# A change to a kernel

A Trainium2 kernel in raw Bass. Each change is traced through the code before it is run; then its result is given, and at the end why.

## The inputs

From the reference program:

~~~python
D_MODEL = 1024
BATCH = 1
SEQ = 512
DEPTH = 2
DEC_BATCH = 1
DEC_SEQ = 32
PAST_LEN = 256
CHUNK = 64
QBLK = 128
RBLK = 16
N_AB = (DEPTH + 1) // 2
N_CD = DEPTH // 2
A_HEADS = 4
A_DK = 128
A_DV = 128
B_HEADS = 4
B_DK = 64
B_DV = 128
B_GATE_RANK = 16
B_GATE_NORM = 16.0
C_HEADS = 8
C_HD = 64
D_HEADS = 8
D_KV_HEADS = 2
D_HD = 64
IDX_HEADS = 4
IDX_DIM = 64
IDX_TOPK_MAX = 256
IDX_SCALE = (IDX_DIM ** -0.5) * (IDX_HEADS ** -0.5)
FFN_HIDDEN = ((8 * D_MODEL // 3 + 255) // 256) * 256
AB_SIZES = (A_HEADS * A_DK, A_HEADS * A_DK, A_HEADS * A_DV, A_HEADS * A_DV,
            B_HEADS * B_DK, B_HEADS * B_DK, B_HEADS * B_DV, B_HEADS * B_DV, B_GATE_RANK)
AB_IN = sum(AB_SIZES)
AB_MIX = A_HEADS * A_DV + B_HEADS * B_DV
CD_SIZES = (C_HEADS * C_HD, C_HEADS * C_HD, C_HEADS * C_HD, C_HEADS,
            D_HEADS * D_HD, D_KV_HEADS * D_HD, D_KV_HEADS * D_HD, IDX_HEADS * IDX_DIM, IDX_DIM, IDX_HEADS)
CD_IN = sum(CD_SIZES)
F32 = jnp.float32
def setup_inputs(seed: int = 0) -> dict:
    key = jax.random.key(seed)
    ks = iter(jax.random.split(key, 32))
    def nrm(shape, scale=1.0, offset=0.0):
        return offset + scale * jax.random.normal(next(ks), shape, dtype=F32)
    return {
        'x_prompt': nrm((BATCH, SEQ, D_MODEL)),
        'x_sample': nrm((DEC_BATCH, DEC_SEQ, D_MODEL)),
        'state_hgrn': nrm((N_AB, DEC_BATCH, A_HEADS, A_DK, A_DV), 0.5),
        'state_gla': nrm((N_AB, DEC_BATCH, B_HEADS, B_DK, B_DV), 1.0),
        'cache_fox_k': nrm((N_CD, DEC_BATCH, PAST_LEN, C_HEADS, C_HD)),
        'cache_fox_v': nrm((N_CD, DEC_BATCH, PAST_LEN, C_HEADS, C_HD)),
        'cache_fox_logf': jax.nn.log_sigmoid(nrm((N_CD, DEC_BATCH, PAST_LEN, C_HEADS), 0.5, 2.0)),
        'cache_dsa_k': nrm((N_CD, DEC_BATCH, PAST_LEN, D_KV_HEADS, D_HD)),
        'cache_dsa_v': nrm((N_CD, DEC_BATCH, PAST_LEN, D_KV_HEADS, D_HD)),
        'cache_dsa_ik': nrm((N_CD, DEC_BATCH, PAST_LEN, IDX_DIM)),
        'norm_mix': nrm((DEPTH, D_MODEL), 0.05, 1.0),
        'norm_ffn': nrm((DEPTH, D_MODEL), 0.05, 1.0),
        'norm_final': nrm((D_MODEL,), 0.05, 1.0),
        'ab_w_in': nrm((N_AB, D_MODEL, AB_IN), D_MODEL ** -0.5),
        'ab_w_out': nrm((N_AB, AB_MIX, D_MODEL), AB_MIX ** -0.5),
        'hgrn_lb_logits': nrm((N_AB + 1, A_HEADS * A_DK), 0.5),
        'hgrn_gnorm': nrm((N_AB, A_DV), 0.05, 1.0),
        'gla_w_gk': nrm((N_AB, B_GATE_RANK, B_HEADS * B_DK), B_GATE_RANK ** -0.5),
        'gla_b_gk': nrm((N_AB, B_HEADS * B_DK), 0.1),
        'gla_gnorm': nrm((N_AB, B_DV), 0.05, 1.0),
        'cd_w_in': nrm((N_CD, D_MODEL, CD_IN), D_MODEL ** -0.5),
        'cd_w_out': nrm((N_CD, CD_MIX, D_MODEL), CD_MIX ** -0.5),
        'fox_f_bias': nrm((N_CD, C_HEADS), 0.1, 2.0),
        'ffn_w_in': nrm((DEPTH, D_MODEL, 2 * FFN_HIDDEN), D_MODEL ** -0.5),
        'ffn_w_out': nrm((DEPTH, FFN_HIDDEN, D_MODEL), FFN_HIDDEN ** -0.5),
    }
def setup_inputs(seed=0):
    import zlib
    import numpy as np
    out = dict(_drawn_inputs(seed))
    spreads = {}
    factors = {}
    for name, (base, spread) in spreads.items():
        noise = np.random.default_rng([zlib.crc32(name.encode()), seed]).standard_normal(out[name].shape)
        drawn = base * np.exp(spread * noise) if base else spread * noise
        out[name] = __import__('jax').numpy.asarray(drawn.astype(out[name].dtype))
    for name, factor in factors.items():
        out[name] = (out[name] * factor).astype(out[name].dtype)
    return out
~~~

## The kernel

This version passes the check below. Parts that the changes do not touch are left out, as marked.

~~~python
from contextlib import ExitStack
import concourse.bass as bass
from concourse import mybir
ALU = mybir.AluOpType
ACT = mybir.ActivationFunctionType
F32 = mybir.dt.float32
F32R = mybir.dt.float32r
BF16 = mybir.dt.bfloat16
U32 = mybir.dt.uint32
AX_X = mybir.AxisListType.X
P = 128
SLOTS = 4
# ... lines 13 to 15 left out
        self.eng, self.sem, self.n = eng, sem, 0
# ... lines 17 to 23 left out
def build(nc, I, O):
    D = I["x_prompt"].shape[2]
    TP = I["x_prompt"].shape[1]
    TS = I["x_sample"].shape[1]
    T = TP + TS
    KT = D // P
    NT = TP // P
    HALF = T // 2
    AH, ADK, ADV = I["state_hgrn"].shape[2:]
    BH, BDK, BDV = I["state_gla"].shape[2:]
    PAST, CH, HD = I["cache_fox_k"].shape[2:]
    DKV = I["cache_dsa_k"].shape[3]
    IDX = I["cache_dsa_ik"].shape[3]
    RANK = I["gla_w_gk"].shape[1]
# ... lines 38 to 40 left out
    BLK = 32
    MID = BLK // 2 - 1
    NB = TP // BLK
# ... lines 44 to 70 left out
    OFG = DKV * HD + 4 * IDX + IDX + 4
    TBW = OFG + CH
# ... lines 73 to 82 left out
    C_LR = len(plan)
    plan.append(cols(w_ab, 0, KT, BLR, RANK))
    order = [("x", k) for k in range(KT)] + [0, C_LR]
# ... lines 86 to 102 left out
    C_BV = len(plan)
# ... lines 104 to 110 left out
        for e, c0 in enumerate([AG + i * P] if kind == "a" else [BG + 2 * i * P, BG + (2 * i + 1) * P]):
# ... lines 112 to 126 left out
    C_M1 = len(plan)
# ... lines 128 to 130 left out
    C_CK = [len(plan) + t for t in range(4)]
    for t in range(4):
        plan.append(cols(w_cd, 0, KT, CK + t * P, P))
    C_CQ = []
    for t in range(4):
        if t == 2:
            C_CV = len(plan)
# ... lines 138 to 147 left out
    for m in range(KT):
        ch = [(whole, (KT, P), slice(0, 4), w_cdo[0:4 * P, m * P:(m + 1) * P].rearrange("(k p) n -> p k n", p=P))]
        for g in range(2):
            r0 = 4 * P + g * 4 * HD
            ch.append((slice(g * HD, g * HD + HD), (KT, P), slice(4, 8),
                       w_cdo[r0:r0 + 4 * HD, m * P:(m + 1) * P].rearrange("(k p) n -> p k n", p=HD)))
# ... lines 154 to 157 left out
    landed = []
    use = [0] * SLOTS
    for c, ch in enumerate(plan):
        use[c % SLOTS] += 16 * len(ch)
        landed.append(use[c % SLOTS])
    order += [c for c in range(C_O0, C_END) if not (C_M1 < c < C_M1 + 4 or C_CV < c < C_CV + 4)]
    order.insert(order.index(C_M1) + 1, "norm")
    jof = {key: j for j, key in enumerate(order)}
    for c0 in (0, C_BV, C_M1, C_CV):
        for c in range(c0 + 1, c0 + 4):
            jof[c] = jof[c0]
    with ExitStack() as ctx:
        def sb(name, shape, dt=F32):
            return ctx.enter_context(nc.sbuf_tensor(name, shape, dt))
        sems = {}
        def sem(name):
            if name not in sems:
                sems[name] = ctx.enter_context(nc.semaphore(name))
            return sems[name]
        xT = sb("xT", [P, KT, T])
        xh, xl = sb("x_hi", [P, KT, T], F32R), sb("x_lo", [P, KT, T], F32R)
# ... lines 179 to 189 stand in the diff
        used = [0]
        def area(n):
            used[0] += n
            assert used[0] <= AR, used[0]
            return arena[:, used[0] - n:used[0]]
        raw_landed = [sem(f"raw_landed{s}") for s in range(SLOTS)]
        hi_done, lo_done, chunk_done = sem("hi_done"), sem("lo_done"), sem("chunk_done")
        job_done = sem("job_done")
        pair_free = [sem("pair_free0"), sem("pair_free1")]
# ... lines 199 to 204 stand in the diff
        o_hi, o_lo = sem("o_hi"), sem("o_lo")
        x_turned, y_turned, y_ready = sem("x_turned"), sem("y_turned"), sem("y_ready")
        s_out = sem("s_out")
# ... lines 208 to 240 left out
        def wait_freed(eng, c, it=0):
            eng.wait_ge(frees(c), jof[c] // 2 + 1 + 2 * it)
# ... lines 243 to 255 left out
        rst = area((NB + 1) * ADV).rearrange("p (n v) -> p n v", n=NB + 1)
        t1, t2, t3, t4 = (area(T) for _ in range(4))
        osb, osq = area(T), area(T)
        lrT = rstd[0:RANK, :]
        m0_only = sb("m0_only", [P, BH * BDK + P + T // 2])[:, :]
        wgk = m0_only[0:RANK, 0:BH * BDK]
        matt = m0_only[:, BH * BDK:BH * BDK + P]
        smask = m0_only[:, BH * BDK + P:BH * BDK + P + T // 2].bitcast(BF16)
        cm = small[:, 1:25]
# ... lines 265 to 271 stand in the diff
        r_kt, r_ktm, r_att, r_attm, r_w, r_r, r_intra, r_o, r_ors, r_tm, r_ot, m0_out = (sem(n) for n in (
            "keys_turned", "keys_copied", "att_done", "att_masked", "update_done", "state_done", "intra_done", "o_done",
            "o_rstd", "o_normed", "o_turned", "m0_out"))
        rss = [small[:, 101 + 5 * e:106 + 5 * e] for e in range(2)]
        def unit(u):
            kind, i = units[u]
            if kind == "a":
                return kind, i, [(0, P, i * ADV, i)], s0h[:, i, :]
            return kind, i, [(e * BDK, BDK, (AH + 2 * i + e) * ADV, AH + 2 * i + e) for e in range(2)], s0g[:, i, :]
# ... lines 281 to 322 left out
        SW = TBW - DKV * HD
        stage = x_area[:, PAST + 3 * T:PAST + 3 * T + (NT + 1) * SW].rearrange("p (i n) -> p i n", i=NT + 1)
        at = PAST + 3 * T + (NT + 1) * SW
# ... lines 326 to 330 left out
        nmx, psums, rec = (small[:, 9 + 8 * n:17 + 8 * n].rearrange("p (r j) -> p r j", j=2) for n in range(3))
        fb = small[:, 49:49 + CH]
        s_m1in, s_m1c, c_turned, c_out, m1_out = (sem(n) for n in ("m1_in", "m1_const", "cache_turned", "cache_taken", "m1_out"))
        tb_out, i_turned, i_out, lf_biased, lf_abs, lf_ready, lf_turned, lf_out, cp_done = (sem(n) for n in (
            "tb_taken", "idx_turned", "idx_taken", "lf_biased", "lf_abs", "lf_ready", "lf_turned", "lf_taken", "cp_done"))
        sc_done, sc_relu, sc_acc, cv_out, k_turned, k_taken = (sem(n) for n in (
            "score_done", "score_relu", "score_added", "cv_taken", "k_turned", "k_taken"))
        at_m, at_l, at_mx, at_e, at_r, at_p, at_t, at_v, at_h, at_o = (sem(n) for n in (
            "att_masks", "att_logits", "att_max", "att_exp", "att_rec", "att_probs", "att_turned", "att_values",
# ... lines 340 to 345 stand in the diff
        NX = len(groups)
        NS = NX // 2
        pairs_end = [6 * (t + 1) - 1 for t in range(4)] + [NX - 1]
        block = ctx.enter_context(nc.Block())
        @block.sync
        def _(sp):
            def load(c, it=0, at=None):
                if c >= SLOTS or not isinstance(it, int):
                    sp.wait_ge(lo_done, c - SLOTS + 1 + 4 * it)
                for parts, shape, sub, src in plan[c]:
                    v = raw[parts, c % SLOTS, 0:shape[0] * shape[1]].rearrange("p (k n) -> p k n", k=shape[0])
                    v = v[:, sub, :] if isinstance(sub, slice) else v[:, sub[0], sub[1]]
                    sp.dma_start(v, src if at is None else at).then_inc(raw_landed[c % SLOTS], 16)
# ... lines 359 to 392 left out
            sp.dma_start(fb, I["fox_f_bias"][0:1, :].broadcast_to([P, CH])).then_inc(s_m1in, 16)
# ... lines 394 to 405 left out
        def _(pool):
# ... lines 407 to 418 left out
            for t in (ident, identb):
                pool.affine_select(out=t[:, :], in_=t[:, :], compare_op=ALU.not_equal, fill=1.0, base=0,
                                   pattern=[[-1, P]], channel_multiplier=1).then_inc(s_const, 1)
            pool.memset(eps_c, EPS).then_inc(s_const, 1)
            def lo(c, it=0):
                pool.wait_ge(hi_done, c + 1 + 4 * it)
                s = c % SLOTS
                pool.tensor_tensor(wl[:, s, :], raw[:, s, :], wh[:, s, :].bitcast(F32), ALU.subtract).then_inc(lo_done, 1)
# ... lines 427 to 434 left out
            pool.memset(smask[:, 0:T:BLK], 0.0).then_inc(s_m0c, 1)
# ... lines 436 to 457 left out
            for c in range(C_M1, C_O1 + LEAD):
                lo(c)
                if c - LEAD in C_CK + C_CQ:
# ... lines 461 to 463 left out
                    pool.tensor_tensor(tile, tile, rstd[:, :], ALU.mult).then_inc(k_scaled, 1)
# ... lines 465 to 469 left out
        def _(act):
            ch = Chain(act, act_s)
            def hi(c, it=0):
                if isinstance(it, int) and c >= C_END:
                    return
                s = c % SLOTS
                act.wait_ge(raw_landed[s], landed[c] + 16 * it)
# ... lines 477 to 482 stand in the diff
                    if k >= 3:
                        act.wait_ge(s_acc, k - 2)
                    act.activation(acc if k == 0 else sq2[:, k % 2, :], xT[:, k, :], ACT.Square).then_inc(s_sq, 1)
                rms(0)
                for k in range(KT):
                    act.wait_ge(s_nt, k + 1)
                    act.activation(xh[:, k, :], ntmp[:, k % NR, :], ACT.Copy).then_inc(s_nh, 1)
            def rms(n, b=6):
                act.wait_ge(s_ss, n + 1)
                act.wait_ge(s_const, 3)
                if n < 4:
                    ch.link(act.activation(two(rstd), ps[:, b:b + 2, 0:HALF], ACT.Ln, bias=eps_c, scale=1.0 / D))
                    act.activation(rstd, rstd, ACT.Exp, scale=-0.5).then_inc(s_rs, 1)
                if n in (2, 4):
# ... lines 497 to 499 left out
                    ins.then_inc(frees("norm") if n == 2 else s_rt, 1)
                    if n == 4:
                        return
                    wait_freed(act, "norm")
# ... lines 504 to 507 left out
            def next_x(n, c0, m):
                wait_freed(act, c0 + m)
                if n < 4:
                    act.activation(xh[:, m, :], xT[:, m, :], ACT.Copy, scale=pc(norm_names[n], m)).then_inc(s_nh, 1)
# ... lines 512 to 514 left out
            def ffn_part(l, cb, itp, hx, n, last=False):
                with act.Fori(0, n // 2) as i:
                    it = itp + i
                    for k in range(4):
# ... lines 519 to 522 left out
                        else:
                            wait_freed(act, cb + k, it)
                            act.activation(oh[:, bass.ds(i * 2 + k // 2, 1), :], fh[:, k // 2:k // 2 + 1, :],
                                           ACT.Copy).then_inc(f_hi, 1)
# ... lines 527 to 534 left out
            def ffn(l):
                with act.Fori(0, 2) as part:
                    ffn_part(l, C_F[l], part * 6, part * PART, PART)
# ... lines 538 to 544 stand in the diff
                    hi(hp[0])
                    hp[0] += 1
            def key_gates(u):
# ... lines 548 to 551 left out
                if kind == "a":
# ... lines 553 to 555 left out
                    act.activation(t2, t2, ACT.Ln).then_inc(u_act, 1)
                else:
                    act.wait_ge(gk_done, i + 1)
                    ch.link(act.activation(two(t1), pair(("gk", u)), ACT.Abs, bias=pc("bgk", i)))
                    ch.link(act.activation(t1, t1, ACT.Exp, scale=-1.0))
                    act.activation(t1, t1, ACT.Ln, bias=ones[:, 0:1]).then_inc(u_act, 1)
            def decays(u):
                kind, a0, d0 = units[u][0], UA[u], UD[u]
# ... lines 564 to 570 stand in the diff
            def query_gate(u):
                ahead(c_query[u])
                if units[u][0] == "a":
                    wait_done(act, c_query[u])
                    act.activation(two(t4), pair(c_query[u]), ACT.Sigmoid).then_inc(u_act, 1)
            def out_gate(u, e):
                c = c_gates[u][e]
                ahead(c)
                act.activation(small[:, 111:112], eps_c, ACT.Sigmoid)
# ... lines 580 to 582 left out
            def turned_keys(u):
# ... lines 584 to 589 left out
                act.activation(ktm[0:TS, NT, :], ps[0:TS, 5, 2 * P:3 * P], ACT.Copy).then_inc(r_ktm, 1)
            def states(u):
                kind, i, hs, s0 = unit(u)
                act.wait_ge(state_final, 2 * (u + 1))
                for ko, kz, vc, hd in hs:
                    for out, n in (("p_", NB - 1), ("s_", NB)):
                        dst = O[out + "hgrn"][0, 0, hd] if kind == "a" else O[out + "gla"][0, 0, hd - AH]
                        act.dma_start(dst, rst[ko:ko + kz, n, :]).then_inc(m0_out, 16)
            def head_out(u, e):
# ... lines 599 to 607 left out
                for m, i0, i1 in token_tiles:
                    r = rss[e][0:m, i0:i1]
                    ins = act.activation(r, r, ACT.Sqrt, bias=eps_c[0:m], scale=1.0 / ADV)
                ins.then_inc(r_ors, 1)
            def head_hi(u, e):
# ... lines 613 to 624 stand in the diff
            take_values(0, 0)
            ahead(C_LR)
            wait_done(act, C_LR)
            jl = 2 * (jof[C_LR] % 2)
            act.activation(two(lrT), ps[0:RANK, jl:jl + 2, 0:HALF], ACT.Copy).then_inc(frees(C_LR), 1)
# ... lines 630 to 632 left out
            take_values(C_BV, AH * ADV)
# ... lines 634 to 656 left out
            def take(c, dst, scale=1.0):
                ahead(c)
                wait_done(act, c)
                act.activation(dst.rearrange("p (h t) -> p h t", h=2), pair(c), ACT.Copy, scale=scale).then_inc(frees(c), 1)
            def relus(n):
                m = P if n < 3 else TS
                for h in range(4):
# ... lines 664 to 666 left out
                    act.activation(relu[0:m, h, 0:nks[n]], ps[0:m, 4 + h, 0:nks[n]], ACT.Relu, scale=1.0 / 16.0).then_inc(sc_relu, 1)
# ... lines 668 to 675 left out
            def take_keys(dst, n, base):
                for i in range(NT + 1):
                    m = P if i < NT else TS
                    act.wait_ge(k_turned, base + i + 1)
                    act.activation(dst[0:m, i, 0:n], ps[0:m, 4 + i % 4, 0:n], ACT.Copy).then_inc(k_taken, 1)
                act.wait_ge(k_taken, base + NT + 1)
            def attention(dsa):
                X0, PX = NX * dsa, 5 * dsa
                def exps(x):
                    act.wait_ge(at_mx, X0 + x + 1)
                    if x >= 4:
                        act.wait_ge(at_t, X0 + x - 3)
# ... lines 688 to 691 left out
                def copy_turned(s):
                    x = 2 * s
                    act.wait_ge(at_t, X0 + x + 1)
                    if s >= 1:
                        act.wait_ge(at_v, X0 + x - 1)
                    tiles = groups[x][1]
                    b = ps[:, x % 6, :]
                    if tiles is None:
                        act.activation(pt[0][:, 0:2 * P], b[:, 0:2 * P], ACT.Copy)
                        act.activation(pt[0][0:TS, 2 * P:3 * P], b[0:TS, 2 * P:3 * P], ACT.Copy).then_inc(at_c[0], 1)
                    else:
                        n = tiles[-1][1] + tiles[-1][2]
                        act.activation(pt[0][:, 0:n], b[:, 0:n], ACT.Copy).then_inc(at_c[0], 1)
                def outputs(x):
                    pi = pairs_end.index(x)
                    act.wait_ge(at_v, X0 + x + 1)
                    b = ps[:, 6 + (PX + pi) % 2, :]
                    if pi < 4:
                        act.activation(oh[:, 4 * dsa + pi, 0:TP], b, ACT.Copy).then_inc(at_h, 1)
                    else:
                        act.activation(oh[:, 4 * dsa:4 * dsa + 4, TP:T], b[:, 0:4 * TS].rearrange("p (t n) -> p t n", t=4), ACT.Copy)\
# ... lines 713 to 715 left out
                for s in range(NS + 1):
                    if s < NS:
                        copy_turned(s)
                    if 2 * s - 1 in pairs_end:
                        outputs(2 * s - 1)
# ... lines 721 to 733 stand in the diff
            act.wait_ge(lf_biased, 2)
            for n, (m, i0, i1) in enumerate(token_tiles):
                a_ = lf_a[0:m, i0:i1]
                ch.link(act.activation(a_, lf_z[0:m, i0:i1], ACT.Abs))
                ch.link(act.activation(a_, a_, ACT.Exp, scale=-1.0))
# ... lines 739 to 741 left out
            take(C_CK[0], kT[:, 0])
            act.wait_ge(lf_ready, 2)
            out_tm("fox_logf", lft)
            for r, parts in enumerate([[(0, 0, P, iqT[:, 0]), (1, 0, P, iqT[:, 1])], [(0, 0, IDX, ikT), (1, IDX, P, ikT)]]):
                act.wait_ge(i_turned, r + 1)
                if r == 1:
                    act.wait_ge(lf_turned, 1)
                    for n0, b, o, m in ((0, 4, 2 * P, 2 * P), (2 * P, 6, 2 * P, 2 * P), (TP + PAST, 5, 2 * P + TS, TS)):
                        act.activation(lf[:, n0:n0 + m], ps[0:CH, b, o:o + m], ACT.Copy).then_inc(lf_out, 1)
                for n, p0, p1, dst in parts:
                    for b, n0, n1 in split:
                        act.activation(dst[p0:p1, n0:n1], ps[p0:p1, 4 + 2 * n + b, 0:n1 - n0], ACT.Copy).then_inc(i_out, 1)
                take(C_CK[r + 1], kT[:, r + 1])
            relus(0)
            take(C_CK[3], kT[:, 3])
            relus(1)
            act.wait_ge(cp_done, 1)
            take(C_CQ[0], qT[:, 0], 1.0 / 8.0)
            relus(2)
            take(C_CQ[1], qT[:, 1], 1.0 / 8.0)
            relus(3)
            for c in range(C_CV, C_CV + 4):
# ... lines 764 to 771 stand in the diff
            out_tm("fox_v", cv)
            take(C_CQ[2], qT[:, 2], 1.0 / 8.0)
            take(C_CQ[3], qT[:, 3], 1.0 / 8.0)
            act.wait_ge(m1_out, 16 * 8)
            take_keys(k_out, CH * HD, 0)
# ... lines 777 to 794 left out
        def _(pe):
# ... lines 796 to 799 left out
            def job(c, xs, it=0, n=KT, M=P, ready=None, ks=None, begin=True, end=True):
                if begin:
                    pe.wait_ge(lo_done, c + 1 + 4 * it)
                    wait_pair(jof[c], 2 * it)
                s, b = c % SLOTS, 2 * (jof[c] % 2)
                ks = ks or list(range(n))
                for k in ks:
                    if ready is not None:
                        ready(k)
                    for a, (w, x) in enumerate(PASSES):
                        for h in range(2):
                            mm = pe.matmul(ps[0:M, b + h, 0:HALF], w[:, s, k * M:(k + 1) * M],
                                           xs[x][:, k, h * HALF:(h + 1) * HALF],
                                           start=(begin and k == ks[0] and a == 0), stop=(end and k == ks[-1] and a == 2))
                if end:
                    mm.then_inc(chunk_done, 1)
            pe.wait_ge(s_const, 3)
            pe.wait_ge(s_in, 16 * (NT + 1))
            for k in range(KT):
# ... lines 819 to 822 left out
                pe.transpose(ps[:, b + 1, 0:TS], xs_in[:, k * P:(k + 1) * P], ident[0:TS, 0:TS]).then_inc(x_turned, 1)
            def first_norm():
                pe.wait_ge(s_par, 16 * len(rows))
                pe.transpose(ps[:, 5, 0:NPR], par_in[0:NPR, :], ident[0:NPR, 0:NPR]).then_inc(s_part, 1)
                norm(0)
            def norm(n, b=6):
# ... lines 829 to 838 left out
            def xready(n):
                return lambda k: pe.wait_ge(s_nl, KT * n + k + 1)
            def turn_caches():
                pe.wait_ge(s_const, 2)
# ... lines 843 to 853 left out
            def ffn_part(l, cb, itp, hx, n, first=False, last=False):
# ... lines 855 to 865 left out
                with pe.Fori(0, 2) as i:
                    for k in range(4):
                        job(cb + 2 * n + k, (oh, ol), itp + i, n=n, ready=lambda k: pe.wait_ge(f_lo, FT * l + hx + k + 1))
            def ffn(l):
                for part in range(2):
                    ffn_part(l, C_F[l], part * 6, part * PART, PART, part == 0)
                ffn_part(l, C_F[l] + 48, 0, 2 * PART, FT - 2 * PART, last=True)
            def out_projection(c0, ready, m0=0):
# ... lines 874 to 879 stand in the diff
                    pe.wait_ge(lo_done, c0 + q + 1)
                    s = (c0 + q) % SLOTS
                    for kk in range(2):
# ... lines 883 to 893 stand in the diff
            def key_jobs(u):
                kind, i, hs, s0 = unit(u)
                if kind == "b":
                    j = jof["gk", u]
                    wait_pair(j)
                    wait_freed(pe, C_LR)
# ... lines 900 to 904 left out
            def at(b, n0, n1):
# ... lines 906 to 914 left out
            def turn_and_score(u):
                pe.wait_ge(u_dve, UD[u + 1])
                if u > 0:
                    pe.wait_ge(r_r, (NB + 1) * u)
                else:
                    pe.wait_ge(s_val, NT + 2)
                for t in range(NT + 1):
                    n = P if t < NT else TS
                    b, o = (4, t * P) if t < 2 else (5, (t - 2) * P)
# ... lines 924 to 929 stand in the diff
                    wait_pair(jof["score", u])
                    scores(u, 1, 2 * (jof["score", u] % 2))
            def update(u, n, out):
                for ko, kz, vc, hd in unit(u)[2]:
                    q = n % 4 * BLK
                    mm = pe.matmul(out[ko:ko + kz], ktm[q:q + BLK, n // 4, ko:ko + kz], val[q:q + BLK, n // 4, vc:vc + ADV],
                                   start=True, stop=True)
                return mm
            def updates(u):
                wait_freed(pe, C_BV)
# ... lines 940 to 945 left out
            def outputs(u):
                kind, i, hs, s0 = unit(u)
                base = (NB + 1) * u
                pe.wait_ge(r_r, base + NB - 3)
                update(u, NB, ps[:, 4, 0:P]).then_inc(r_w, 1)
                pe.wait_ge(r_r, base + NB)
                for e, (ko, kz, vc, hd) in enumerate(hs):
                    ob = obank(e)
                    if e:
                        wait_freed(pe, ("score", u))
                        pe.wait_ge(r_r, base + NB + 1)
# ... lines 957 to 964 left out
                    for n in range(1, NB + 1):
                        t, o = n // 4, n % 4 * BLK
                        st = rst[ko:ko + kz, n - 1, :] if n < NB else s0[ko:ko + kz, :]
                        mm = pe.matmul(ps[o:o + BLK, ob + t // NT, t % NT * P:(t % NT + 1) * P],
                                       q2[ko:ko + kz, u % 2, n * BLK:(n + 1) * BLK], st,
                                       start=False, stop=True, skip_group_check=True, tile_position=(ko, o))
                    mm.then_inc(r_o, 1)
            def turn_outputs(u, e):
                j = jof["turn", u, e]
                pe.wait_ge(r_tm, 2 * (heads_before[u] + e + 1))
                wait_pair(j)
                for t in range(NT + 1):
                    n0, n1 = t * P, min(T, (t + 1) * P)
                    mm = pe.transpose(at(2 * (j % 2), n0, n1), ktm[0:n1 - n0, t, :], ident[0:n1 - n0, 0:n1 - n0])
                mm.then_inc(r_ot, 1)
# ... lines 980 to 986 stand in the diff
            pe.wait_ge(s_val, NT)
            tm_section(C_BV, BH * BDV)
            for u in range(NU):
                more, g = u + 1 < NU, list(c_gates[u])
# ... lines 991 to 993 left out
                else:
                    job(g.pop(0), X0)
# ... lines 996 to 998 left out
                else:
                    heads = [k for k in range(KT) if k != unit(u)[2][0][3]]
                    job(C_O0, (oh, ol), ready=lambda k: pe.wait_ge(o_lo, KT - 1), ks=heads, end=False)
# ... lines 1002 to 1035 left out
            def attention(dsa):
                X0, PX = NX * dsa, 5 * dsa
# ... lines 1038 to 1047 left out
                def masks(x):
# ... lines 1049 to 1052 left out
                    if tiles is None:
                        for k, t, e, _, _, _, o in heads_of(x):
                            if dsa:
                                mm = pe.matmul(L[o:o + 32, 0:KS], identb[0:TS, 0:TS], mb[4][0:TS, :], start=True, stop=False,
                                               skip_group_check=True, tile_position=(0, o))
                            else:
                                pe.matmul(L[o:o + 32, 0:KS], sel[0:96, k, 0:TS], cp[0:96, TP:W], start=True, stop=False,
                                          skip_group_check=True, tile_position=(0, o))
                                mm = pe.matmul(L[o:o + 32, PAST:KS], identb[0:TS, 0:TS], caus[0:TS, 0:TS], start=False, stop=False,
                                               skip_group_check=True, tile_position=(0, o))
# ... lines 1063 to 1070 left out
                def logits(s):
# ... lines 1072 to 1074 left out
                    if tiles is None:
                        for x in pair_x:
                            L = ps[:, x % 6, :]
                            for k, t, e, ks_, kc_, _, o in heads_of(x):
# ... lines 1079 to 1081 left out
                                mm = pe.matmul(L[o:o + 32, PAST:KS], q[:, TP:T], ks_[:, TP:T], start=False, stop=True,
                                               skip_group_check=True, tile_position=(e * HD, o))
# ... lines 1084 to 1092 left out
                def turn(x):
                    pe.wait_ge(at_p, X0 + x + 1)
# ... lines 1095 to 1144 left out
            def turn_keys(src, base):
                for i in range(NT + 1):
# ... lines 1147 to 1149 left out
                    for t in range(len(src)):
                        mm = pe.transpose(ps[0:n, 4 + i % 4, t * P:(t + 1) * P], src[t][:, i * P:i * P + n], ident[:, :])
                    mm.then_inc(k_turned, 1)
            X1 = (xh, xl)
            pe.wait_ge(c_out, 5)
            def mixer_norm():
# ... lines 1156 to 1163 stand in the diff
            turn_idx([(4 * IDX, IDX), (3 * IDX, P)])
            pe.wait_ge(lf_ready, 2)
            for i in range(NT + 1):
                n = P if i < NT else TS
                b, o = (4 + i // 2 * 2, (2 + i % 2) * P) if i < NT else (5, 2 * P + TS)
                mm = pe.transpose(ps[0:CH, b, o:o + n], lft[0:n, i, :], ident[0:n, 0:n])
            mm.then_inc(lf_turned, 1)
            job(C_CK[2], X1)
            scores(0)
            job(C_CK[3], X1)
            scores(1)
            job(C_CQ[0], X1)
            scores(2)
            job(C_CQ[1], X1)
# ... lines 1178 to 1184 stand in the diff
            turn_keys([kT[:, t, :] for t in range(4)], 0)
            wait_freed(pe, C_CQ[3])
            wait_freed(pe, C_CQ[2])
# ... lines 1188 to 1221 left out
        def _(dve):
# ... lines 1223 to 1228 left out
            for k in range(KT):
# ... lines 1230 to 1232 left out
                dve.tensor_copy(xT[:, k, TP:T], ps[:, b + 1, 0:TS]).then_inc(pair_free[k % 2], 1)
# ... lines 1234 to 1236 left out
            def first_norm():
                def lo_part(k):
                    dve.wait_ge(s_nh, k + 1)
                    dve.tensor_tensor(xl[:, k, :], ntmp[:, k % NR, :], xh[:, k, :].bitcast(F32), ALU.subtract).then_inc(s_nl, 1)
                dve.wait_ge(s_part, 1)
                dve.tensor_copy(par[:, 0:NPR], ps[:, 5, 0:NPR]).then_inc(s_part, 1)
                dve.wait_ge(s_part, 2)
                dve.wait_ge(s_rs, 1)
                for k in range(KT):
                    if k >= NR:
                        dve.wait_ge(s_nl, k - NR + 1)
                    dve.scalar_tensor_tensor(out=ntmp[:, k % NR, :], in0=xT[:, k, :], scalar=pc("mix0", k), in1=rstd[:, :],
                                             op0=ALU.mult, op1=ALU.mult).then_inc(s_nt, 1)
# ... lines 1250 to 1252 left out
            def add_back(n, c0):
                def rest(m):
                    if n < 4:
                        dve.wait_ge(s_nh, KT * n + m + 1)
                        dve.scalar_tensor_tensor(out=xl[:, m, :], in0=xT[:, m, :], scalar=pc(norm_names[n], m),
                                                 in1=xh[:, m, :].bitcast(F32), op0=ALU.mult, op1=ALU.subtract).then_inc(s_nl, 1)
# ... lines 1259 to 1316 left out
            def key_gates(u):
                kind, i, hs, s0 = unit(u)
                c0, d0, a0 = c_key[u], UD[u], UA[u]
                if kind == "a":
# ... lines 1321 to 1323 left out
                    dve.tensor_scalar(t1, t2, -1.0, 1.0, ALU.mult, ALU.add).then_inc(u_dve, 1)
                else:
                    key = ("gk", u)
                    dve.wait_ge(u_act, a0 + 1)
# ... lines 1328 to 1330 left out
            def decays(u):
                kind, d0, a0, p = units[u][0], UD[u], UA[u], PRE[units[u][0]]
                dve.wait_ge(u_act, a0 + 1)
                dve.wait_ge(u_dve, d0 + p)
                dve.wait_ge(s_m0c, 2)
                dve.tensor_tensor_scan(t3, smask[:, :], t2, 0.0, ALU.mult, ALU.add).then_inc(u_dve, 1)
# ... lines 1337 to 1341 left out
                dve.tensor_tensor(blocks(t2), b, mid.broadcast_to([P, NB + 1, BLK]), ALU.subtract).then_inc(u_dve, 1)
                dve.tensor_tensor(c3(tail_), end, mid, ALU.subtract).then_inc(u_dve, 1)
                dve.tensor_copy(c3(ee), mid).then_inc(u_dve, 1)
                dve.wait_ge(u_dve, d0 + p + 4)
                dve.tensor_tensor(ee[:, 1:NB], ee[:, 1:NB], tail_[:, 0:NB - 1], ALU.add).then_inc(u_dve, 1)
            def keys(u):
                if u >= 2:
                    dve.wait_ge(r_o, heads_before[u - 1])
                dve.wait_ge(u_act, UA[u + 1])
                if units[u][0] == "a":
                    dve.tensor_tensor(kp[:, u % 2, :], t1, t2, ALU.mult).then_inc(u_dve, 1)
                else:
                    wait_done(dve, c_key[u])
                    dve.tensor_tensor(two(kp[:, u % 2, :]), two(t2), pair(c_key[u]), ALU.mult).then_inc(frees(c_key[u]), 1)
            def queries(u):
                r, cq = u % 2, c_query[u]
                wait_done(dve, cq)
                if units[u][0] == "a":
                    dve.wait_ge(u_act, UA[u] + 2)
                    dve.tensor_tensor(two(qp[:, r, :]), two(t4), pair(cq), ALU.mult).then_inc(frees(cq), 1)
                    wait_freed(dve, cq)
                    dve.tensor_tensor(qp[:, r, :], qp[:, r, :], t3, ALU.mult).then_inc(q_decayed, 1)
                    dve.wait_ge(q_decayed, units[u][1] + 1)
                else:
                    dve.scalar_tensor_tensor(out=two(qp[:, r, :]), in0=pair(cq), scalar=BDK ** -0.5, in1=two(t3),
                                             op0=ALU.mult, op1=ALU.mult).then_inc(frees(cq), 1)
# ... lines 1368 to 1370 left out
            def out_gate(u, e):
                c = c_gates[u][e]
                dve.wait_ge(gate_sig, heads_before[u] + e + 1)
                dve.tensor_tensor(two(gate[:, e, :]), two(gate[:, e, :]), pair(c), ALU.mult).then_inc(frees(c), 1)
# ... lines 1375 to 1385 left out
            def states(u):
                for n in range(NB):
                    dve.wait_ge(r_w, NW * u + min(n + 1, 4))
                    w = ps[:, 4 + n % 4, n // 4 * P:(n // 4 + 1) * P]
                    if n == 0:
                        dve.tensor_copy(rst[:, 0, :], w).then_inc(r_r, 1)
                    else:
                        dve.wait_ge(r_r, (NB + 1) * u + n)
                        dve.scalar_tensor_tensor(out=rst[:, n, :], in0=rst[:, n - 1, :], scalar=ex[u % 2][:, n:n + 1], in1=w,
                                                 op0=ALU.mult, op1=ALU.add).then_inc(r_r, 1)
            def final_states(u):
                dve.wait_ge(r_w, NW * u + 5)
                dve.scalar_tensor_tensor(out=rst[:, NB, :], in0=unit(u)[3], scalar=ex[u % 2][:, NB:NB + 1], in1=ps[:, 4, 0:P],
# ... lines 1399 to 1405 stand in the diff
                dve.wait_ge(r_w, NW * (u + 1))
                for m, i0, i1 in token_tiles:
                    r = rss[e][0:m, i0:i1]
# ... lines 1409 to 1412 left out
                by_value = lambda ap: ap.rearrange("p (t v) -> p t v", v=ADV)
                r = rss[e][:, 0:NT].rearrange("p (t o) -> p t o", o=1).broadcast_to([P, NT, ADV])
                dve.tensor_tensor(ktm[:, 0:NT, :], by_value(ps[:, ob, :]), r, ALU.mult).then_inc(r_tm, 1)
                dve.tensor_scalar(ktm[0:TS, NT, :], ps[0:TS, ob + 1, 0:P], rss[e][0:TS, NT:NT + 1], None, ALU.mult).then_inc(r_tm, 1)
# ... lines 1417 to 1428 left out
            def head_lo(u, e):
# ... lines 1430 to 1433 left out
                dve.tensor_tensor(ol[:, hd, :], osb, oh[:, hd, :].bitcast(F32), ALU.subtract).then_inc(o_lo, 1)
# ... lines 1435 to 1536 left out
            def attention(dsa):
                X0, PX = NX * dsa, 5 * dsa
# ... lines 1539 to 1644 left out
def kernel(**inputs):
# ... lines 1646 to 1649 left out
    arrays, I, O = {}, {}, {}
    for name in _INS:
        a = np.ascontiguousarray(inputs[name])
        arrays[f"in_{name}"] = a
        I[name] = nc.dram_tensor(f"in_{name}", a.shape, mybir.dt.from_np(a.dtype), kind="ExternalInput").ap()
# ... lines 1655 to 1666 left out
~~~

## The check

Each version is built for the chip and then run in the instruction-level simulator with its race detector on. The run must end, and the outputs must be finite and agree with the reference within bounds. A version can fail by a data race, a semaphore race, a deadlock, NaN or inf, wrong values, a read of memory that it has not written, or a refusal by the build. The simulator fills memory that was never written with NaN and refuses most reads of bytes that still belong to an earlier tile.

## Change 1, to the kernel above

~~~diff
--- before.py
+++ after.py
@@ -179,11 +179,14 @@
         oh, ol = sb("o_hi", [P, KT, T], F32R), sb("o_lo", [P, KT, T], F32R)
         raw = sb("w_raw", [P, SLOTS, EW])
         wh, wl = sb("w_hi", [P, SLOTS, EW], F32R), sb("w_lo", [P, SLOTS, EW], F32R)
+        rest_sb = oh[0:TS, 0, 0:512]
+        rows2 = ol[:, KT - 1, 0:KT * 2 * TS].rearrange("p (k t) -> p k t", k=KT)
+        ident_r = sb("ident_r", [TS, TS], F32R)
         ident = sb("ident", [P, P])
         identb = sb("identb", [P, P], BF16)
         ones = sb("ones", [P, P])
-        par = sb("par", [P, 64])
-        small = sb("small", [P, 128])
+        par = sb("par", [P, 52])
+        small = sb("small", [P, 112])
         AR = 17408
         arena = sb("arena", [P, AR])
         ps = ctx.enter_context(nc.psum_tensor("ps", [P, 8, 512], F32))
@@ -199,6 +202,7 @@
         dve_s, act_s, pe_s, pool_s = sem("dve_s"), sem("act_s"), sem("pe_s"), sem("pool_s")
         s_in, s_par, s_const = sem("s_in"), sem("s_par"), sem("s_const")
         s_part = sem("s_part")
+        rest_copied, rest_added, rows_paired = sem("rest_copied"), sem("rest_added"), sem("rows_paired")
         s_sq, s_ss, s_rs, s_nt, s_nh, s_nl = (sem(n) for n in ("sq_done", "ss_done", "rstd_done", "norm_done", "norm_hi", "norm_lo"))
         f_sig, f_mul, f_hi, f_lo = sem("f_sig"), sem("f_mul"), sem("f_hi"), sem("f_lo")
         s_acc, s_rt, x_scaled, k_scaled = sem("squares_added"), sem("rcol_done"), sem("x_scaled"), sem("k_scaled")
@@ -265,7 +269,7 @@
         lb, oml = small[:, 25:29], small[:, 29:33]
         tail_, ee = small[:, 33:33 + NB + 1], small[:, 50:50 + NB + 1]
         ex = [small[:, 67 + 17 * r:84 + 17 * r] for r in range(2)]
-        tx = sb("tx", [P, 2, NB + 1])
+        tx = sb("tx", [P, 2, 2])
         s_m0in, s_m0c, gk_done, u_act, u_dve = (sem(n) for n in ("m0_in", "m0_const", "gk_done", "unit_act", "unit_dve"))
         s_val, s_lb, gate_sig, q_decayed, state_final, att_parts = (sem(n) for n in (
             "val_done", "lb_done", "gate_sig", "q_decayed", "state_final", "att_parts"))
@@ -340,6 +344,7 @@
             "att_hi", "att_lo"))
         at_c = [sem("att_copied0"), sem("att_copied1")]
         N_M0_OUT = sum(2 * (1 if kind == "a" else 2) for kind, _ in units)
+        SECTIONS = [0, C_BV, C_M1, C_CV]
         groups = [(2 * t + e, tiles) for t in range(4)
                   for tiles in ([(0, 0, P), (1, P, 2 * P)], [(2, 0, 3 * P)], [(3, 0, 4 * P)]) for e in range(2)]
         groups += [(w, None) for w in range(2)]
@@ -477,6 +482,10 @@
                 if c >= SLOTS:
                     wait_done(act, c - SLOTS, it)
                 act.activation(wh[:, s, :], raw[:, s, :], ACT.Copy).then_inc(hi_done, 1)
+            def pair_rows(n):
+                act.wait_ge(s_nl, KT * (n + 1))
+                for x, at in ((xh, 0), (xl, TS)):
+                    act.activation(rows2[:, :, at:at + TS], x[:, :, TP:T], ACT.Copy).then_inc(rows_paired, 1)
             def first_norm():
                 for k in range(KT):
                     act.wait_ge(pair_free[k % 2], k // 2 + 1)
@@ -538,7 +547,9 @@
                 ffn_part(l, C_F[l] + 48, 0, 0, FT - 2 * PART, last=True)
             for c in range(LEAD):
                 hi(c)
+            act.activation(ident_r[:, :], ident[0:TS, 0:TS], ACT.Copy).then_inc(rest_copied, 1)
             first_norm()
+            pair_rows(0)
             hp = [LEAD]
             def ahead(c):
                 while hp[0] <= c + LEAD:
@@ -564,7 +575,7 @@
                 scale = 1.0 if kind == "a" else 1.0 / 16.0
                 act.wait_ge(u_dve, d0 + PRE[kind] + 5)
                 act.activation(ex[u % 2], ee, ACT.Exp, scale=scale).then_inc(u_act, 1)
-                act.activation(tx[:, u % 2, :], tail_, ACT.Exp, scale=scale).then_inc(u_act, 1)
+                act.activation(tx[:, u % 2, :], tail_[:, NB - 1:NB + 1], ACT.Exp, scale=scale).then_inc(u_act, 1)
                 act.activation(t3, t2, ACT.Exp, scale=scale).then_inc(u_act, 1)
                 act.wait_ge(u_act, a0 + (5 if kind == "a" else 4))
                 act.activation(t2, t2, ACT.Exp, scale=-scale).then_inc(u_act, 1)
@@ -613,12 +624,19 @@
                 h = heads_before[u] + e
                 wait_freed(act, ("turn", u, e))
                 act.activation(oh[:, unit(u)[2][e][3], :], osb, ACT.Copy).then_inc(o_hi, 1)
+            def copy_rest(c0, N):
+                act.activation(rest_sb[:, 0:N], ps[TS:2 * TS, 2 * (jof[c0] % 2), 0:N], ACT.Copy).then_inc(rest_copied, 1)
+            def wait_rest(c0):
+                act.wait_ge(rest_added, SECTIONS.index(c0) + 1)
             def take_values(c0, v0):
                 for c in range(c0, c0 + 4):
                     ahead(c)
                 wait_done(act, c0 + 3)
                 for i in range(NT):
+                    if i == 2:
+                        copy_rest(c0, 512)
                     act.activation(val[:, i, v0:v0 + 512], ps[:, 4 + i, :], ACT.Copy).then_inc(s_val, 1)
+                wait_rest(c0)
                 act.activation(val[0:TS, NT, v0:v0 + 512], ps[0:TS, 2 * (jof[c0] % 2), :], ACT.Copy).then_inc(frees(c0), 1)
             act.wait_ge(s_lb, 2)
             act.activation(cm[:, 4:12], cm[:, 4:12], ACT.Exp).then_inc(s_lb, 1)
@@ -721,13 +739,17 @@
                     if s + 2 < NS:
                         exps(2 * s + 4)
                         exps(2 * s + 5)
+            pair_rows(2)
             hp[0] = C_M1 + LEAD
             for c in range(C_M1, C_M1 + 4):
                 ahead(c)
             rms(2, 2 * (jof["norm"] % 2))
             wait_done(act, C_M1 + 3)
-            for i in [NT] + list(range(NT)):
+            copy_rest(C_M1, TBW)
+            for i in range(NT + 1):
                 m, b = (P, 4 + i) if i < NT else (TS, 2 * (jof[C_M1] % 2))
+                if i == NT:
+                    wait_rest(C_M1)
                 act.activation(dv[0:m, i, :], ps[0:m, b, 0:P], ACT.Copy, scale=rcol[0:m, i:i + 1])
                 act.activation(stage[0:m, i, :], ps[0:m, b, P:TBW], ACT.Copy, scale=rcol[0:m, i:i + 1]).then_inc(tb_out if i < NT else frees(C_M1), 1)
             ahead(C_CK[0])
@@ -764,8 +786,11 @@
                 ahead(c)
             wait_done(act, C_CV + 3)
             act.wait_ge(sc_acc, 16)
+            copy_rest(C_CV, CH * HD)
             for i in range(NT + 1):
                 m, b = (P, 4 + i) if i < NT else (TS, 2 * (jof[C_CV] % 2))
+                if i == NT:
+                    wait_rest(C_CV)
                 act.activation(cv[0:m, i, :], ps[0:m, b, :], ACT.Copy, scale=rcol[0:m, i:i + 1]).then_inc(cv_out if i < NT else frees(C_CV), 1)
             act.wait_ge(cv_out, NT)
             act.wait_ge(frees(C_CV), jof[C_CV] // 2 + 1)
@@ -874,6 +899,19 @@
                 for m in range(m0, KT):
                     job(c0 + m, (oh, ol), ready=ready)
             first_norm()
+            def add_rest(c0, N):
+                def run(k):
+                    if k == 4:
+                        n = SECTIONS.index(c0) + 1
+                        pe.wait_ge(rest_copied, n + 1)
+                        pe.matmul(ps[0:TS, 2 * (jof[c0] % 2), 0:N], ident_r[:, :], rest_sb[:, 0:N], start=False, stop=True,
+                                  skip_group_check=True).then_inc(rest_added, 1)
+                return run
+            def both_ready(f, g):
+                def run(k):
+                    f(k)
+                    g(k)
+                return run
             def tm_section(c0, N, ready=None, between=None):
                 wait_pair(jof[c0])
                 for q in range(KT // 2):
@@ -883,11 +921,16 @@
                         k = 2 * q + kk
                         if ready is not None:
                             ready(k)
-                        for i in range(NT + 1):
-                            out = ps[:, 4 + i, 0:N] if i < NT else ps[0:TS, 2 * (jof[c0] % 2), 0:N]
+                        for i in range(NT):
                             for a, (w, x) in enumerate(PASSES):
-                                mm = pe.matmul(out, (xh, xl)[x][:, k, i * P:min(T, (i + 1) * P)], w[:, s, kk * N:(kk + 1) * N],
-                                               start=(k == 0 and a == 0), stop=(k == KT - 1 and a == 2))
+                                pe.matmul(ps[:, 4 + i, 0:N], (xh, xl)[x][:, k, i * P:(i + 1) * P], w[:, s, kk * N:(kk + 1) * N],
+                                          start=(k == 0 and a == 0), stop=(k == KT - 1 and a == 2))
+                    if q == 0:
+                        pe.wait_ge(rows_paired, 4 if c0 >= C_M1 else 2)
+                    for kk in range(2):
+                        for w in (wh, wl):
+                            mm = pe.matmul(ps[0:2 * TS, 2 * (jof[c0] % 2), 0:N], rows2[:, 2 * q + kk, :], w[:, s, kk * N:(kk + 1) * N],
+                                           start=(q + kk == 0 and w is wh), stop=(2 * q + kk == KT - 1 and w is wl))
                     mm.then_inc(chunk_done, 1)
                     if q == 0 and between is not None:
                         between()
@@ -924,6 +967,7 @@
                     mm = pe.transpose(ps[0:n, b, o:o + P], kp[:, u % 2, t * P:t * P + n], ident[:, :])
                 mm.then_inc(r_kt, 1)
                 if u == 0:
+                    add_rest(C_BV, BH * BDV)(4)
                     pe.wait_ge(s_val, 2 * NT)
                 scores(u, 0, 6)
                 if last(u):
@@ -980,7 +1024,7 @@
             X0 = (xh, xl)
             pe.wait_ge(s_part, 2)
             tm_section(0, AH * ADV, ready=xready(0))
-            job(C_LR, X0, M=RANK)
+            job(C_LR, X0, M=RANK, ready=add_rest(0, AH * ADV))
             pe.wait_ge(s_m0in, 64)
             key_jobs(0)
             job(c_query[0], X0)
@@ -1156,8 +1200,9 @@
                 wait_pair(jof["norm"])
                 norm(2, 2 * (jof["norm"] % 2))
             tm_section(C_M1, TBW, ready=xready(2), between=mixer_norm)
-            job(C_CK[0], X1)
+            job(C_CK[0], X1, ready=add_rest(C_M1, TBW))
             pe.wait_ge(tb_out, NT)
+            wait_freed(pe, C_M1)
             turn_idx([(0, P), (P, P)])
             job(C_CK[1], X1)
             pe.wait_ge(i_out, 4)
@@ -1178,7 +1223,7 @@
             scores(3)
             pe.wait_ge(sc_relu, 16)
             tm_section(C_CV, CH * HD)
-            job(C_CQ[2], X1)
+            job(C_CQ[2], X1, ready=add_rest(C_CV, CH * HD))
             job(C_CQ[3], X1)
             pe.wait_ge(cv_out, NT)
             pe.wait_ge(k_scaled, 4)
@@ -1399,7 +1444,7 @@
                                          op0=ALU.mult, op1=ALU.add).then_inc(r_r, 1)
                 dve.wait_ge(r_r, (NB + 1) * (u + 1))
                 for n in (NB - 1, NB):
-                    dve.tensor_scalar(rst[:, n, :], rst[:, n, :], tx[:, u % 2, n:n + 1], None, ALU.mult).then_inc(state_final, 1)
+                    dve.tensor_scalar(rst[:, n, :], rst[:, n, :], tx[:, u % 2, n - NB + 1:n - NB + 2], None, ALU.mult).then_inc(state_final, 1)
             def head_norm(u, e):
                 h, ob = heads_before[u] + e, obank(e)
                 dve.wait_ge(r_ors, h + 1)
~~~

### Trace

1. Hunks in order.
- Allocation: `rest_sb = oh[0:TS, 0, 0:512]`, `rows2` is 512 columns of `ol[:, 7]` viewed [128, 8, 64], new `ident_r` [32, 32] F32R; `par` 64→52, `small` 128→112.
- New semaphores `rest_copied`, `rest_added`, `rows_paired`.
- `tx` shrinks to [P, 2, 2].
- `SECTIONS = [0, C_BV, C_M1, C_CV]`.
- ACT `pair_rows(n)`: copies sample columns of `xh`, `xl` into `rows2`.
- ACT start: copy `ident` → `ident_r`, then `pair_rows(0)` after `first_norm()`.
- `decays`: Exp of `tail_[:, 15:17]` only.
- `copy_rest`, `wait_rest` in `take_values`.
- `pair_rows(2)`; C_M1 evacuation reordered, sample tile last.
- C_CV evacuation gets `copy_rest`, `wait_rest`.
- PE `add_rest`: identity matmul into `ps[0:32, bank]`.
- `tm_section`: sample rows computed as a 64-partition group from `rows2`.
- `add_rest` calls for the four sections; `wait_freed(pe, C_M1)` added.
- DVE reads `tx` with shifted index.

2. Sizes: TP=512, TS=32, T=544, KT=8, NT=4, NB=16, SLOTS=4. `rows2` takes 8·64=512 ≤ 544 columns. TBW = 128+256+64+4+8 = 460 ≤ 512. The highest printed `small` slices are `rss[1]` = 106:111 and `111:112`, both inside 112. `par` is written `par[:, 0:NPR]`; NPR is left out. Net SBUF change per partition: +128 −48 −64 −120 bytes, a decrease.

3. `tx`: n=15 gives 0:1, n=16 gives 1:2, matching `tail_[:, 15:17]`. The values match the old ones.

4. Who writes `ident` before the new read? Pool: `pool.affine_select(out=t[:, :], in_=t[:, :], ...).then_inc(s_const, 1)` for `ident` and `identb`, then `pool.memset(eps_c, EPS).then_inc(s_const, 1)`, so `s_const` reaches 3. PE guards its use with `pe.wait_ge(s_const, 3)` before the first transpose. The Trainium skill, "Trainium Architecture — The Big Picture", states that engines run in parallel and synchronise only through semaphores, so ACT needs its own chain to that write.

5. What ACT waits on before the copy. The diff shows the neighbours: `for c in range(LEAD): hi(c)`, then `act.activation(ident_r[:, :], ident[0:TS, 0:TS], ACT.Copy)`, then `first_norm()`. `hi(c)` is printed whole: `act.wait_ge(raw_landed[s], landed[c] + 16 * it)`, then `if c >= SLOTS: wait_done(act, c - SLOTS, it)`, then the copy. `ch = Chain(act, act_s)` is built before it; the class is mostly left out and the printed line only stores fields. ACT's only printed wait on `s_const` is in `rms`, reached inside `first_norm()`, after the new copy.

6. Is there a transitive order through `raw_landed`? In SP's `load(c)`, the wait on `lo_done` (Pool, issued after the constants) applies only for `c >= SLOTS`. So chunks 0..3 land with no dependence on Pool. LEAD's value is left out, so it has to be bounded from the printed lines. If LEAD were 5 or more, `hi(4)` would wait for job 0 to be done. Job 0 is the first step of `tm_section(0, ..., ready=xready(0))`, which waits on `s_nl`; `s_nl` comes from DVE `lo_part`, which waits on `s_nh`, raised in ACT's `first_norm()`, issued after the `hi` loop. That cycle would hang the passing version, so LEAD ≤ 4 and neither extra wait is taken. SP's instructions before the first `load` (lines 359 to 392) are left out.

7. Finding: on the printed lines, ACT's read of `ident[0:32, 0:32]` has no semaphore chain to Pool's write of `ident`. The weight DMA likely takes longer than Pool's preamble, so the bytes may be right in time, but nothing orders the pair. This is a read-after-write race in SBUF, present on every schedule, within the first few ACT instructions.

8. `rest_copied` counts: ident copy →1, sections →2, 3, 4, 5. `add_rest` waits n+1 with n = 1..4, i.e. 2, 3, 4, 5. One engine increments it, and the sections' increments are separated by `wait_rest`. `rest_added` waits 1..4 match one increment per section. `rows_paired`: 2 after `pair_rows(0)`, 4 after `pair_rows(2)`; PE waits 2 for sections 0 and C_BV, 4 for C_M1 and C_CV. These agree.

9. Deadlock test, section 0. ACT `pair_rows(0)` waits `s_nl` ≥ 8, which DVE gives from `s_nh` without PE section work. PE at q=0 waits `rows_paired` ≥ 2, which is then met. At q=1 PE needs `lo_done` ≥ 2, supplied by `hi` and `ahead`. ACT runs `take_values(0, 0)`: `ahead(3)` issues up to chunk 3+LEAD, `copy_rest` at i=2, then `wait_rest(0)`. PE raises `rest_added` inside `job(C_LR)` at k=4, which first needs `lo_done` ≥ C_LR+1. C_LR follows the four chunks of section 0, so `ahead` has already issued it for LEAD ≥ 1. The pair for C_LR has the other parity, since it follows 0 in `order`. No cycle shows.

10. Arithmetic of the new group. Partitions 0:32 get xh·wh + xh·wl, partitions 32:64 get xl·wh + xl·wl; `start` is set only at q=0, kk=0, `wh`, and `stop` at k=7, `wl`. `add_rest` uses `start=False`. The Trainium skill, "PSUM — Partial Sum Buffer", states that the written bits stay set until a later first matmul covers that bank and quadrant, so the identity matmul adds. The neighbouring job starts on the other pair's banks. The sum is the old three passes plus the small lo·lo term.

11. PSUM overlap. `copy_rest` reads quadrant 1 of the bank; the PE add writes quadrant 0 only after `rest_copied`. ACT's read of quadrant 0 follows `wait_rest`. The same-bank accesses are therefore ordered. `copy_rest` reads partitions 32:64 and writes 0:32; both starts are quadrant-aligned, and the Trainium skill does not say whether ScalarE accepts the shift.

12. Aliases. `rest_sb` reuse: each `copy_rest` follows the previous `wait_rest`, which ACT took on the matmul's completion. `rows2` in `ol[:, 7]`: section C_BV reads it before any `head_lo` writes `ol`, because `turn_and_score(0)` comes later on PE and `head_lo` depends on it. `pair_rows(2)` waits `s_nl` ≥ 24, produced after the FFN out-projection that reads `ol`; those waits are partly left out. C_CV reads `rows2` before the attention outputs, whose `ol` writes are left out.

13. C_M1 reorder: `tb_out` ≥ 4 no longer implies the sample `stage` copy, and the added `wait_freed(pe, C_M1)` covers it before `turn_idx`.

14. Weighing. The unordered read of `ident` in step 7 is the one fault the printed lines show, and it comes before all other new accesses. A refusal at build for the partition-shifted copy or the F32R operands is possible but not shown. A wait hidden in SP's left-out preamble could close the race. The forecast is a data race on `ident` between Pool's `affine_select` and ACT's copy to `ident_r`.

Verdict before the run: it fails with a data race (chance of passing: 17 in 100).

### Result

The version failed with a data race.

~~~text
RaceCondition: Single-core race (core 0)
READ(ident) without proper synchronization with prior op WRITE(ident) which is Pool instruction #10, but this READ is only synchronized with Pool instructions through #4.
Prior Instruction I-720 :  PL TensorScalarAffineSelect out=[dt.float32@ident_set:[[128, 128], [1, 128]]] in=[R[Pool_val_1065353216_721], dt.float32@ident_set:[[128, 128], [1, 128]]] base=0 pattern=[[-1, 128]] channel_multiplier=1 compare_op=AluOpType.not_equal fill_value=nan  update:S[s_const]++1
Current Instruction I-1024 : ACT Activation out=[dt.float32r@ident_r_set:[[32, 32], [1, 32]]] in=[dt.float32@ident_set:[[128, 32], [1, 32]], 0, 1, 0] func=ActivationFunctionType.Copy  update:S[rest_copied]++1
~~~

## Trying a fix

Step 7 of the trace found this fault: Pool's `affine_select` on `ident` is instruction #10 of the message, while ACT's copy to `ident_r` is ordered only through Pool #4. The repair supplies an ACT wait on `s_const` before that copy.

~~~diff
--- before.py
+++ after.py
@@ -548,4 +548,5 @@
             for c in range(LEAD):
                 hi(c)
+            act.wait_ge(s_const, 3)
             act.activation(ident_r[:, :], ident[0:TS, 0:TS], ACT.Copy).then_inc(rest_copied, 1)
             first_norm()
~~~

The count of 3 is the one that PE takes before its first transpose and that `rms` takes anyway, so both identities are written when ACT copies. Pool raises it before its work on chunks and does not need ACT for it, so no cycle appears. No semaphore count or space changes. The remaining risk is a second fault hidden so far, in the aliases `rest_sb` and `rows2` or in a left-out order around `add_rest(C_BV, BH * BDV)`. Chance of passing: 77 in 100.

The patched version deadlocked.

~~~text
DeadlockException: Deadlock detected!
simulate(): machine quiescent with 54 timeline(s) still parked — deadlock:
  core 0 I-11587: parked on SemWait { wait: SyncWait { sync_type: semaphore, id: 109, ant_name: Some("pair_free1"), wait_mode: sem_ge_imm, wait_value: Some(60), wait_reg: None }, receive_overhead_ns: 11 }
  core 0 I-1770: parked on SemWait { wait: SyncWait { sync_type: semaphore, id: 119, ant_name: Some("rest_added"), wait_mode: sem_ge_imm, wait_value: Some(3), wait_reg: None }, receive_overhead_ns: 8 }
  core 0 I-1771: parked on DeviceAcquire { device: Engine { engine: Activation, component: WAIT_STAGE }, role: OTHER, parts: DeviceParts { mask: 65535, mode: 0 } }
  core 0 I-1773: parked on DeviceAcquire { device: Engine { engine: Activation, component: WAIT_STAGE }, role: OTHER, parts: DeviceParts { mask: 65535, mode: 0 } }
[cut]
~~~

### A second try, on top of the first

The race of the first try is gone, and a deadlock that it hid shows. One parked wait is on `rest_added` for 3: ACT's `wait_rest(C_M1)`. The other is on `pair_free1` for 60, likely the `wait_pair` of `job(C_CK[0], ...)`. `order.insert(order.index(C_M1) + 1, "norm")` puts "norm" between the two, so `jof[C_CK[0]]` is `jof[C_M1] + 2`: the same pair. The job waits until ACT frees C_M1, and ACT waits for the add, which sits inside that job at `k == 4`. After sections 0 and C_CV the next job has the other pair. The add now goes before the job. With the sample tile last, `tb_out` at NT no longer covers its `stage` and `dv` copies, on which left-out readers may rest, so the tile goes first again.

~~~diff
--- before.py
+++ after.py
@@ -748,5 +748,5 @@
             wait_done(act, C_M1 + 3)
             copy_rest(C_M1, TBW)
-            for i in range(NT + 1):
+            for i in [NT] + list(range(NT)):
                 m, b = (P, 4 + i) if i < NT else (TS, 2 * (jof[C_M1] % 2))
                 if i == NT:
@@ -1202,5 +1202,6 @@
                 norm(2, 2 * (jof["norm"] % 2))
             tm_section(C_M1, TBW, ready=xready(2), between=mixer_norm)
-            job(C_CK[0], X1, ready=add_rest(C_M1, TBW))
+            add_rest(C_M1, TBW)(4)
+            job(C_CK[0], X1)
             pe.wait_ge(tb_out, NT)
             wait_freed(pe, C_M1)
~~~

PE's add now waits only for `rest_copied` at 4, which ACT raises right after job C_M1 + 3 and the norm, so the cycle is cut. ACT then copies the sample tile, frees the pair, and `job(C_CK[0], X1)` starts. The counts stay as they were, and `tb_out` again covers all five tiles. What may still fail is the later reuse of `rest_sb` and `rows2` beside left-out attention lines, or the section at C_CV, neither of which has been reached yet. Chance of passing: 82 in 100.

The patched version passed the check.

The passing run bears out both cures: the wait orders ACT's copy after Pool's write, and the early add cuts the cycle; the patched version was not run on a chip. It gives up no overlap with `job(C_CK[0], X1)`: that job waits for the pair of C_M1 in either version. Sample-last was also taken back on a guess at left-out readers; no run shows that need or tested that hunk alone. `wait_freed(pe, C_M1)` looks redundant in either tile order, since `job(C_CK[0], X1)` before it already waits for ACT to free that pair.

## Why change 1 failed

The race is decided by the rule of the Trainium skill, "Trainium Architecture — The Big Picture": engines run in parallel and synchronize only through semaphores. Before the change, the printed early reader of `ident` was PE, protected by `pe.wait_ge(s_const, 3)`; the new reader on ACT had no such wait before it. The added wait covers the last write of `ident`, so it is a cure, not a silenced check.

The second fault follows from another rule: work that lets a buffer be freed must not sit behind a wait for that same buffer. In section `C_M1` the add sat inside a job whose bank pair ACT frees only after the add. The early add needs only ACT's copy of the upper rows, and so breaks the cycle.

A chip is exposed to the race too (not run): if the copy runs first, `ident_r` holds bytes that are not yet the identity, and the matmul in `add_rest` adds wrong values into the sample rows.

The trace in hindsight. Step 7 decided the first run, built on step 5 (ACT's printed `s_const` wait comes after the copy) and step 6 (LEAD ≤ 4, so no chain through `lo_done`). Step 6 rested on left-out SP lines. The message shows some order with Pool, but it stops short of the write of `ident`, so the doubt of step 14 closes. The build accepted the partition-shifted `copy_rest` and the F32R operands, since the run started, and the patched version passed with both; this settles step 11's doubt for the check, not for the chip.

Step 10 is false for section `C_M1` where it says the neighbouring job starts on the other pair's banks: "norm" lies between the two, which puts `job(C_CK[0])` on the same pair. Steps 9 and 14 missed the deadlock, because step 9 tested only section 0. Steps 2, 9 and 12 also leaned on left-out lines (`NPR`, `LEAD`, the writes of `ol`); the pass of the patched version shows no fault there. Step 13 is right that `tb_out` no longer covered the sample `stage` copy and that the added wait does; whether left-out readers rest on `tb_out` alone stays open.

To carry over. When a change adds a read of a tile on an engine other than its writer (here `ident`, which Pool builds), list the reading engine's waits before the new instruction and check that one of them, directly or through a chain of other waits, comes after the last write has completed. For a tile that an engine's compute wrote, as here, a wait on the landing semaphore of a DMA does so only if that DMA was itself issued after such a wait, or by the writer after an explicit drain. When one helper is added to several sections, test each section for a cycle: the next job may not start on the other pair.
